# Hybrid state-space, short-convolution and cross-attention layer with top-4 mixture of experts

A Trainium2 kernel in raw Bass, and a series of changes to it. Each change is traced through the code, then its result is given.

The kernel runs 256 prompt tokens and 8 sample tokens through a state-space and short-convolution mixer, cross-attention and a top-4 mixture of experts, with activations held feature-major in SBUF. The sync queue streams weight chunks through a ring of four slots, the pool queue moves states and caches, the tensor engine fills PSUM banks, and the scalar and vector engines empty them. Before the expert loop, bank order comes from `bank_filled` and the two emptied counters. The expert loop takes a pair of experts per iteration: gathered tokens go through bank[3] and bank[4] into `xg`, gate and up through bank[0] and bank[1], down through bank[2], and the scatter back into `moeT` through bank[6] and bank[7]. Counting semaphores such as `xg_ready`, `gu_read`, `dn_read` and `misc_read` order the engines there, with thresholds computed from the iteration index.

## The inputs

The reference program's inputs, by name, type and shape:

~~~text
x_prompt: float32 [1, 256, 1024]
x_sample: float32 [8, 1, 1024]
mem_prompt: float32 [1, 256, 1024]
state_ssm: float32 [1, 8, 16, 64, 128]
state_mamba_conv: float32 [1, 8, 3, 2048]
state_short_conv: float32 [1, 8, 2, 1024]
cache_mem_k: float32 [1, 8, 256, 4, 256]
cache_mem_v: float32 [1, 8, 256, 4, 256]
norm_mix: float32 [1, 1024]
w_in: float32 [1, 1024, 8208]
w_mconv: float32 [1, 4, 2048]
b_mconv: float32 [1, 2048]
dt_bias: float32 [1, 16]
a_log: float32 [1, 16]
d_skip: float32 [1, 16]
norm_ssm: float32 [1, 1024]
w_sconv: float32 [1, 3, 1024]
w_out: float32 [1, 1024, 1024]
norm_xattn: float32 [1, 1024]
norm_mem: float32 [1, 1024]
w_xq: float32 [1, 1024, 1024]
w_xk: float32 [1, 1024, 1024]
w_xv: float32 [1, 1024, 1024]
w_xo: float32 [1, 1024, 1024]
norm_moe: float32 [1, 1024]
w_router: float32 [1, 1024, 32]
b_router: float32 [1, 32]
w_gate_up: float32 [1, 32, 1024, 2048]
b_gate_up: float32 [1, 32, 2048]
w_down: float32 [1, 32, 1024, 1024]
b_down: float32 [1, 32, 1024]
norm_final: float32 [1024]
~~~

## The kernel

This version passes the check below. Parts that the changes do not touch are left out, as marked.

~~~python
from contextlib import ExitStack
import concourse.bass as bass
from concourse import mybir
F32 = mybir.dt.float32
I32 = mybir.dt.int32
ALU = mybir.AluOpType
ACT = mybir.ActivationFunctionType
AX = mybir.AxisListType
P = 128
D = 1024
KB = D // P
TP, TS = 256, 8
T = TP + TS
TILES = [(0, 128), (128, 128), (256, 8)]
H, HD, NST, G = 16, 64, 128, 4
CONV = 2048
XB = CONV // P
NM, XH = 256, 4
E, CAP, LIMIT, ALPHA = 32, 64, 7.0, 1.702
PAIRS, MAXP = E // 2, -(-T // CAP)
SLOTS, CW = 4, 512
EPS = 1e-6
A_, D_ = "act", "dve"
PLAN = [("par", 2, A_), ("mst", 1, A_), ("sst", 1, A_), ("xT", 8, A_), ("memT", 4, A_),
# ... lines 25 to 36 left out
JOB, WHO = {}, []
# ... lines 38 to 40 left out
def emptied_before(i, who):
    return sum(1 for w in WHO[:i] if w == who)
class Steps:
    def __init__(self, eng, sem):
        self.eng, self.sem, self.n, self.off = eng, sem, 0, 0
    def __call__(self, ins):
        self.n += 1
        ins.then_inc(self.sem, 1)
        self.eng.wait_ge(self.sem, self.off + self.n)
def build(nc, a, outs):
    with ExitStack() as ctx:
        def sb(name, shape, dt=F32):
            return ctx.enter_context(nc.sbuf_tensor(name, shape, dt))
        def sem(name):
            return ctx.enter_context(nc.semaphore(name))
        bank = [ctx.enter_context(nc.psum_tensor(f"bank{i}", [P, 512], F32)) for i in range(8)]
# ... lines 57 to 76 left out
        XBC, Z, GA, SCC, SCV, SCB, GB = 0, 16, 24, 32, 40, 48, 56
# ... lines 78 to 125 left out
        def cut(n):
            at[0] += n
            return moe[:, at[0] - n:at[0]]
# ... lines 129 to 151 left out
        def pcol(i):
            return par[:, i // P, i % P:i % P + 1]
        MW, MB_, SW, NSSM, NMIX, NXA, NMEM, NMOE, NFIN = 0, 64, 80, 104, 112, 120, 128, 136, 144
# ... lines 155 to 175 left out
        S = {n: sem(n) for n in names}
        def filled(eng, name, k=0):
            i = JOB[name] + k
            eng.wait_ge(bank_filled, i + 1)
            return bank[i % 8]
        def emptied(eng, name, k=0):
            i = JOB[name] + k
            eng.wait_ge(act_emptied if WHO[i] == A_ else dve_emptied, emptied_before(i + 1, WHO[i]))
        def free_bank(pe, name, k=0):
            i = JOB[name] + k
            if i >= 8:
                w = WHO[i - 8]
                pe.wait_ge(act_emptied if w == A_ else dve_emptied, emptied_before(i - 7, w))
            return bank[i % 8]
        block = ctx.enter_context(nc.Block())
        def wcols(w, c0):
            return w[0].rearrange("(k p) n -> p k n", p=P)[:, :, c0:c0 + CW]
# ... lines 193 to 203 left out
        NCH = len(chunks)
        CH = {"w_xk": 16, "w_xv": 18, "w_out": 20, "w_xq": 22, "k": 24, "v": 28, "w_xo": 32}
        assert NCH == 34
        def slot(i):
            return ring[:, i % SLOTS]
        def chunk_in(eng, i):
            eng.wait_ge(slot_full[i % SLOTS], 16 * (i // SLOTS + 1))
            return slot(i)
        wgu = a["w_gate_up"][0].rearrange("e (k p) n -> e p k n", p=P)
        wdn = a["w_down"][0].rearrange("e (k p) n -> e p k n", p=P)
        def moe_chunk(pair, j):
            if j < 8:
                return wgu[bass.ds(pair * 2 + j // 4, 1), :, :, (j % 4) * CW:(j % 4 + 1) * CW].rearrange(
                    "e p k n -> (e p) k n")
            return wdn[bass.ds(pair * 2 + (j - 8) // 2, 1), :, :, (j % 2) * CW:(j % 2 + 1) * CW].rearrange(
                "e p k n -> (e p) k n")
        @block.sync
        def _(sp):
            sp.dma_start(xtokin[:, 0:2, :], a["x_prompt"][0].rearrange("(t p) n -> p t n", p=P)).then_inc(x_in, 16)
            sp.dma_start(xtokin[0:TS, 2, :], a["x_sample"].rearrange("b s n -> (b s) n")).then_inc(x_in, 16)
            for i, (src, _) in enumerate(chunks):
                if i >= SLOTS:
# ... lines 226 to 240 left out
            def rest(it, pair):
                for j in range(SLOTS, 12):
                    sp.wait_ge(S["chunk_done"], it * 12 + (j - 3))
                    sp.dma_start(slot(NCH + j), moe_chunk(pair, j)).then_inc(slot_full[(NCH + j) % SLOTS], 16)
# ... lines 245 to 250 left out
            for j in range(SLOTS, 12):
                sp.wait_ge(S["chunk_done"], n * (12 * PAIRS) + (12 * (PAIRS - 1) + j - 3))
                e = E - 2 + (j // 4 if j < 8 else (j - 8) // 2)
                src = wgu[e] if j < 8 else wdn[e]
# ... lines 255 to 258 left out
            emptied(sp, "yT", 5)
            sp.dma_start(outs[1].rearrange("b s n -> (b s) n"), yout[0:TS, 2, :]).then_inc(S["y_out"], 16)
            sp.wait_ge(S["y_out"], 32)
        @block.gpsimd
        def _(pool):
# ... lines 264 to 280 left out
            emptied(pool, "fin", 1)
            pool.dma_start(outs[2][0, 0].rearrange("(x y) p n -> (y p) x n", y=2), finst).then_inc(S["fin_out"], 16)
            sin = a["state_ssm"][0].rearrange("b (x y) p n -> b (y p) x n", y=2)
            sout = outs[7][0].rearrange("b (x y) p n -> b (y p) x n", y=2)
            pool.wait_ge(S["state_free"], 1)
            for b in range(TS + 2):
                if b >= 2:
                    pool.wait_ge(S["state_new"], b - 1)
                    pool.dma_start(sout[b - 2], sst[:, b % 2]).then_inc(state_out[b % 2], 16)
                    pool.wait_ge(state_out[b % 2], 16 * (b // 2))
                if b < TS:
                    if b >= 2:
                        emptied(pool, "bcs", 2 * b - 3)
                    pool.dma_start(sst[:, b % 2], sin[b]).then_inc(state_in[b % 2], 16)
            emptied(pool, "kp", 3)
            pool.dma_start(outs[5][0, 0].rearrange("(m p) h d -> p m (h d)", p=P), ktok).then_inc(S["kv_out"], 16)
            emptied(pool, "vp", 3)
            pool.dma_start(outs[6][0, 0].rearrange("(m p) h d -> p m (h d)", p=P), vtok).then_inc(S["kv_out"], 16)
            pool.wait_ge(S["kv_out"], 32)
            pool.wait_ge(S["fin_out"], 16)
            pool.wait_ge(S["rows_out"], 64)
            pool.wait_ge(S["copy_out"], 32)
        @block.scalar
        def _(s):
            st = Steps(s, act_step)
            def copy(out, in_, scale=1.0):
                return s.activation(out, in_, ACT.Copy, scale=scale)
            def done(ins):
                return ins.then_inc(act_emptied, 1)
            rows = [(0, 0, "w_mconv", 64), (0, 64, "b_mconv", 16), (0, 80, "w_sconv", 24), (0, 104, "norm_ssm", 8),
                    (0, 112, "norm_mix", 8), (0, 120, "norm_xattn", 8), (1, 0, "norm_mem", 8),
# ... lines 312 to 360 left out
            def root(name, out, n, div=D):
                b = filled(s, name)
                done(s.activation(out, b[:, 0:n], ACT.Sqrt, bias=eps[:, 0:1], scale=1.0 / div))
# ... lines 364 to 372 left out
            def proj_blocks(n0, groups):
                base = JOB["proj"] + n0
                with s.Fori(0, groups) as g:
                    for j in range(8):
                        s.wait_ge(bank_filled, g * 8 + (base + j + 1))
                        copy(projT[:, bass.ds(g * 8 + (n0 + j), 1), :].rearrange("p a n -> p (a n)"),
                             bank[(base + j) % 8][:, 0:T]).then_inc(act_emptied, 1)
# ... lines 380 to 397 left out
            s.wait_ge(S["acum_read"], 1)
            s.activation(small[:, 64:112], small[:, 64:112], ACT.Exp).then_inc(S["dw_exp"], 1)
            for c in range(2):
                b = filled(s, f"btok{c}")
# ... lines 402 to 435 left out
            for g in range(G):
                b = filled(s, "gn", g)
                done(s.activation(rgrp[:, g, :], b[:, 0:T], ACT.Sqrt, bias=eps[:, 0:1], scale=1.0 / 256))
            def square_h():
                s.activation(sqh, hT[:], ACT.Square).then_inc(S["h_squared"], 1)
# ... lines 441 to 446 left out
            for t in range(2):
                for hh in range(2):
# ... lines 449 to 451 left out
                    for h in range(2):
                        j = 8 * t + 2 * hh + h
                        ins = s.activation(pr[:, t, 2 * hh + h, :], b[:, h * 256:h * 256 + 256], ACT.Exp,
                                           bias=small[:, j:j + 1], accum_out=small[:, 16 + j:17 + j])
                        if h == 0:
                            st(ins)
                    done(ins)
            for h in range(4):
                b = filled(s, "pT", h)
                done(copy(pT[:, h], b[:, :].rearrange("p (m t) -> p m t", m=2)))
            for k in range(4):
                b = filled(s, "o", k)
                done(copy(oT[:, 2 * k:2 * k + 2, 0:TP], b[:, :].rearrange("p (a t) -> p a t", a=2)))
            emptied(s, "sT")
            s.activation(sP, sP, ACT.Exp, bias=small[0:32, 32:33], accum_out=small[0:32, 33:34]).then_inc(S["s_exp"], 1)
            b = filled(s, "sP")
            done(copy(sPT, b[:, 0:64].rearrange("p (m c) -> p m c", m=2)))
            for i in range(4):
                b = filled(s, "so", i)
                done(copy(oT[:, :, TP + 2 * i:TP + 2 * i + 2].rearrange("p k b -> p b k"),
                          b[:, 0:16].rearrange("p (b k) -> p b k", b=2)))
            emptied(s, "xo", 7)
            square_h()
            root("h2ss", rinv[:], T)
            s.wait_ge(S["lg_ready"], 1)
            s.activation(gts, gts, ACT.Exp).then_inc(S["lg_exp"], 1)
            for t, (_, n) in enumerate(TILES):
                for k in range(2):
                    b = filled(s, "xtok", 2 * t + k)
                    done(copy(xtok[0:n, t, 512 * k:512 * k + 512], b[0:n, :]))
            def gathered(n):
                s.wait_ge(S["xg_full"], n)
                for k in range(2):
                    copy(xg[:, 4 * k:4 * k + 4, :], bank[3 + k][:, :].rearrange("p (a n) -> p a n", a=4))\
                        .then_inc(S["xg_ready"], 1)
            gathered(1)
            s.wait_ge(S["passes_ready"], 1)
            n = s.value_load(npass[0:1, 0:1], min_val=0, max_val=MAXP - 1)
            with s.Fori(0, n * PAIRS + PAIRS) as it:
                for e in range(2):
                    s.wait_ge(S["bias_gate"], it * 2 + (e + 1))
                    s.activation(sig, gate, ACT.Sigmoid, scale=ALPHA).then_inc(S["sig_ready"], 1)
                gathered(it + 2)
            s.wait_ge(S["moe_summed"], 1)
            square_h()
            root("fss", rinv[:], T)
            for t, (_, n) in enumerate(TILES):
                for k in range(2):
                    b = filled(s, "yT", 2 * t + k)
                    done(copy(yout[0:n, t, 512 * k:512 * k + 512], b[0:n, :]))
        @block.vector
        def _(v):
            st = Steps(v, dve_step)
            def done(ins):
                return ins.then_inc(dve_emptied, 1)
            def bc(x, n):
                return x.unsqueeze(2).to_broadcast([x.shape[0], x.shape[1], n])
            st(v.memset(small[:], 0.0))
            st(v.memset(dts[:], 0.0))
            v.memset(eps[:], EPS).then_inc(S["consts_set"], 1)
            def norm(name, dst, src, r, n, gain, out):
                emptied(v, name)
                st(v.reciprocal(r, r))
                for k in range(KB):
                    v.scalar_tensor_tensor(out=dst[:, k, 0:n], in0=src[:, k, 0:n], scalar=pcol(gain + k), in1=r,
                                           op0=ALU.mult, op1=ALU.mult).then_inc(S[out], 1)
            norm("xss", xnT, hT, rinv[:], T, NMIX, "x_normed")
            norm("mss", mnT, mnT, small[:, 0:NM], NM, NMEM, "mem_normed")
            v.wait_ge(S["mem_normed"], 8)
            v.wait_ge(small_in, 112)
            b = filled(v, "dt")
            st(v.tensor_tensor(out=dts[:, 0, 0:2], in0=b[:, 0:32].rearrange("p (t h) -> p t h", t=2),
                               in1=dtb[:].unsqueeze(1).to_broadcast([P, 2, H]), op=ALU.add))
            done(v.tensor_tensor(out=dts[0:TS, 0, 2], in0=b[0:TS, 32:48], in1=dtb[0:TS, :], op=ALU.add))
            emptied(v, "dt")
            v.scalar_tensor_tensor(out=dts[:, 1], in0=dts[:, 0], scalar=-1.0, in1=dts[:, 0], op0=ALU.mult, op1=ALU.max).then_inc(S["dt_abs"], 1)
# ... lines 528 to 544 left out
            def blk_of(buf, i, c0, c1):
                return buf[:, bass.ds(i, 1), c0:c1].rearrange("p a n -> p (a n)")
            def weight(i):
                return par[:, 0, bass.ds(i, 1)]
# ... lines 549 to 562 left out
            for k in range(3):
# ... lines 564 to 566 left out
                if k < 2:
                    st(ins)
            ins.then_inc(S["convolved"], 1)
            emptied(v, "proj", 47)
            v.tensor_tensor(out=projT[:, SCC:SCC + 8, :], in0=projT[:, SCC:SCC + 8, :],
# ... lines 572 to 603 left out
            def heads(x, n):
                return x.rearrange("p (h n) -> p h n", h=n)
# ... lines 606 to 644 left out
            v.memset(tmp[:, 8:16], 0.0).then_inc(S["state_free"], 1)
            xs_s = conv[:, 0:8, TP:T]
            b = filled(v, "dec")
            st(v.tensor_tensor(out=dtx, in0=xs_s, in1=b[:, 0:64].rearrange("p (h s) -> p h s", h=8), op=ALU.mult))
            done(v.tensor_copy(dec, b[:, 64:128].rearrange("p (h s) -> p h s", h=8)))
            v.wait_ge(S["dec_ready"], 1)
            def by_group(x):
                return x.rearrange("p (g y) n -> p g y n", y=2)
            def rows_of(b):
                return b[:, :].rearrange("p (g n) -> p g n", g=G).unsqueeze(2).to_broadcast([P, G, 2, P])
            for i in range(TS):
                s_ = sst[:, i % 2]
                v.wait_ge(state_in[i % 2], 16 * (i // 2 + 1))
# ... lines 658 to 665 left out
                emptied(v, "bcs", 2 * i + 1)
                st(v.tensor_reduce(yT[:, :, TP + i], prod, AX.X, ALU.add))
            st(v.tensor_tensor(out=dtx, in0=xs_s, in1=bc(dsk[:, :], TS), op=ALU.mult))
            v.tensor_tensor(out=yT[:, :, TP:T], in0=yT[:, :, TP:T], in1=dtx, op=ALU.add).then_inc(S["scratch_free"], 1)
            v.wait_ge(S["scratch_free"], 1)
            v.wait_ge(S["z_silu"], 1)
# ... lines 672 to 681 left out
            def add_to_h(name):
                for k in range(KB):
                    b = filled(v, name, k)
                    done(v.tensor_tensor(out=hT[:, k, :], in0=b[:, 0:T], in1=hT[:, k, :], op=ALU.add))
                emptied(v, name, 7)
            add_to_h("wo")
            norm("h1ss", xnT, hT, rinv[:], T, NXA, "xn_ready")
            for n in range(4):
                t, hh = n // 2, n % 2
                j = 8 * t + 2 * hh
                b = filled(v, "att", n)
                v.tensor_reduce(small[:, j:j + 2], b[:, :].rearrange("p (h m) -> p h m", h=2), AX.X, ALU.max,
                                negate=True).then_inc(S["att_max"], 1)
            for t in range(2):
                emptied(v, "att", 2 * t + 1)
                r = small[:, 16 + 8 * t:20 + 8 * t]
                st(v.reciprocal(r, r))
                v.tensor_tensor(out=pr[:, t], in0=pr[:, t], in1=bc(r, 256), op=ALU.mult).then_inc(S["probs_ready"], 1)
            for u in range(2):
                v.wait_ge(state_out[u], 16 * (TS // 2))
            for i in range(TS):
                keys = chunk_in(v, CH["k"] + i // 2).rearrange("p (b m n) c -> p b m (n c)", b=2, m=2)
                for hh in range(2):
                    b = filled(v, "qb", 2 * i + hh)
                    for h in range(2):
                        for m in range(2):
                            c = m * 32 + i * 4 + 2 * hh + h
                            ins = v.tensor_tensor_reduce(junk, keys[:, i % 2, m, (2 * hh + h) * 256:(2 * hh + h + 1) * 256],
                                                         b[:, h * 256:h * 256 + 256], 1.0, 0.0, ALU.mult, ALU.add,
                                                         scs[:, c:c + 1])
                            if h + m < 2:
                                st(ins)
                    done(ins)
                    emptied(v, "qb", 2 * i + hh)
            b = filled(v, "sT")
            st(v.tensor_reduce(small[0:32, 32:33], b[0:32, 0:256], AX.X, ALU.max, negate=True))
            done(v.tensor_copy(sP, b[0:32, 0:256]))
            v.wait_ge(S["s_exp"], 1)
            st(v.reciprocal(small[0:32, 33:34], small[0:32, 33:34]))
            v.tensor_scalar(sP, sP, small[0:32, 33:34], None, ALU.mult).then_inc(S["s_probs"], 1)
            add_to_h("xo")
            norm("h2ss", xnT, hT, rinv[:], T, NMOE, "xn_ready")
            v.wait_ge(S["kv_out"], 32)
            v.wait_ge(S["fin_out"], 16)
            st(v.memset(gts, 0.0))
            st(v.memset(eqm, 0.0))
            st(v.memset(msk, 0.0))
            st(v.memset(zer, 0.0))
            b = filled(v, "rt")
            for t, (_, n) in enumerate(TILES):
                ins = v.tensor_tensor(out=lg[0:n, t], in0=b[0:n, t * E:t * E + E], in1=brt[0:n, :], op=ALU.add)
            done(ins)
            emptied(v, "rt")
            for t, (_, n) in enumerate(TILES):
                l, tp = lg[0:n, t], top[0:n, t]
                st(v.max(tp, l))
                st(v.tensor_scalar(gts[0:n, t], l, tp[:, 0:1], None, ALU.subtract))
            v.memset(top[:, 2, 4:8], 0.0).then_inc(S["lg_ready"], 1)
            v.wait_ge(S["lg_ready"], 1)
            for t, (_, n) in enumerate(TILES):
                l, tp, nd = lg[0:n, t], top[0:n, t], need[0:n, t:t + 1]
                st(v.tensor_scalar(msk[0:n, t], l, tp[:, 3:4], None, ALU.is_gt))
                st(v.tensor_scalar(eqm[0:n, t], l, tp[:, 3:4], None, ALU.is_equal))
                st(v.tensor_reduce(nd, msk[0:n, t], AX.X, ALU.add))
                st(v.tensor_scalar(nd, nd, -1.0, 4.0, ALU.mult, ALU.add))
                st(v.tensor_tensor_scan(cum[0:n, t], eqm[0:n, t], zer[0:n, :], 0.0, ALU.add, ALU.add))
                st(v.tensor_scalar(cum[0:n, t], cum[0:n, t], nd, None, ALU.is_le))
                st(v.tensor_tensor(out=eqm[0:n, t], in0=eqm[0:n, t], in1=cum[0:n, t], op=ALU.mult))
                ins = v.tensor_tensor(out=msk[0:n, t], in0=msk[0:n, t], in1=eqm[0:n, t], op=ALU.add)
                if t < 2:
                    st(ins)
            ins.then_inc(S["mask_ready"], 1)
            v.wait_ge(S["mask_ready"], 1)
            v.wait_ge(S["lg_exp"], 1)
            st(v.tensor_tensor(out=gts, in0=gts, in1=msk, op=ALU.mult))
            for t, (_, n) in enumerate(TILES):
                nd = need[0:n, 4 + t:5 + t]
                st(v.tensor_reduce(nd, gts[0:n, t], AX.X, ALU.add))
                st(v.reciprocal(nd, nd))
                st(v.tensor_scalar(gts[0:n, t], gts[0:n, t], nd, None, ALU.mult))
            b = filled(v, "rank")
            for t, (_, n) in enumerate(TILES):
                st(v.scalar_tensor_tensor(out=eqm[0:n, t], in0=b[0:n, t * E:t * E + E], scalar=1.0, in1=msk[0:n, t],
                                          op0=ALU.add, op1=ALU.mult))
            done(v.tensor_reduce(small[0:1, 0:1], b[0:1, 3 * E:4 * E], AX.X, ALU.max))
            for p in range(MAXP + 1):
                st(v.tensor_scalar(rkp[:, :, p * E:p * E + E], eqm, -1.0 - CAP * p, None, ALU.add))
            emptied(v, "rank")
            st(v.tensor_scalar(small[0:1, 1:2], small[0:1, 0:1], float(CAP), None, ALU.is_gt))
            for p in range(2, MAXP):
                st(v.scalar_tensor_tensor(out=small[0:1, 1:2], in0=small[0:1, 0:1], scalar=float(CAP * p),
                                          in1=small[0:1, 1:2], op0=ALU.is_gt, op1=ALU.add))
            v.tensor_copy(npass[0:1, 0:1], small[0:1, 1:2]).then_inc(S["passes_ready"], 1)
            def select(it, gated):
                dst = selG if gated else selT
                for t, (_, n) in enumerate(TILES):
                    for j in range(2):
                        g = gts[0:n, t, bass.ds((it % PAIRS) * 2 + j, 1)] if gated else None
                        ins = v.tensor_scalar(dst[0:n, t, j * CAP:j * CAP + CAP], iota[0:n, :],
                                              rkp[0:n, t, bass.ds(it * 2 + j, 1)], g,
                                              ALU.is_equal, ALU.mult if gated else ALU.bypass)
                ins.then_inc(S["selg_ready" if gated else "sel_ready"], 1)
            v.memset(moeT[:, 0:4], 0.0).then_inc(S["gu_read"], 1)
            v.memset(moeT[:, 4:8], 0.0).then_inc(S["misc_read"], 1)
            v.wait_ge(S["consts_set"], 2)
            select(0, False)
            v.wait_ge(S["gu_read"], 1)
            v.wait_ge(S["misc_read"], 1)
            v.wait_ge(S["passes_ready"], 1)
            n = v.value_load(npass[0:1, 0:1], min_val=0, max_val=MAXP - 1)
            n0 = st.n
            def eight(b):
                return b[:, :].rearrange("p (j n) -> p j n", j=8)
            with v.Fori(0, n * PAIRS + PAIRS) as it:
                st.n, st.off = n0, it * 6
                pair = it % PAIRS
                for e in range(2):
                    v.wait_ge(S["chunk_done"], it * 12 + (4 * e + 2))
                    v.tensor_tensor(out=gate, in0=eight(bank[0]), in1=bc(bgu[:, bass.ds(pair * 32 + 16 * e, 8)], CAP),
                                    op=ALU.add).then_inc(S["gu_read"], 1)
                    v.wait_ge(S["gu_read"], it * 4 + (2 * e + 2))
                    v.tensor_scalar(gate, gate, LIMIT, None, ALU.min).then_inc(S["bias_gate"], 1)
                    v.wait_ge(S["chunk_done"], it * 12 + (4 * e + 4))
                    v.tensor_tensor(out=up, in0=eight(bank[1]), in1=bc(bgu[:, bass.ds(pair * 32 + (16 * e + 8), 8)], CAP),
                                    op=ALU.add).then_inc(S["gu_read"], 1)
                    v.wait_ge(S["gu_read"], it * 4 + (2 * e + 3))
                    st(v.tensor_scalar(up, up, LIMIT, -LIMIT, ALU.min, ALU.max))
                    v.wait_ge(S["bias_gate"], it * 2 + (e + 1))
                    st(v.scalar_tensor_tensor(out=up, in0=up, scalar=1.0, in1=gate, op0=ALU.add, op1=ALU.mult))
                    v.wait_ge(S["sig_ready"], it * 2 + (e + 1))
                    v.tensor_tensor(out=act[e], in0=up, in1=sig, op=ALU.mult).then_inc(S["h_act"], 1)
                    if e == 0:
                        v.wait_ge(S["xg_full"], it + 1)
                        select(it + 1, False)
                        select(it, True)
                for e in range(2):
                    v.wait_ge(S["chunk_done"], it * 12 + (10 + 2 * e))
                    v.tensor_tensor(out=ypT[:, :, e * CAP:e * CAP + CAP], in0=eight(bank[2]),
                                    in1=bc(bdn[:, bass.ds(pair * 16 + 8 * e, 8)], CAP), op=ALU.add)\
                        .then_inc(S["dn_read"], 1)
                for k in range(12):
                    b = bank[6 + k % 2]
                    v.wait_ge(S["misc_full"], it * 12 + (k + 1))
                    if k == 0:
                        ins = v.tensor_copy(gT[:, 0:P], b[:, 0:P])
                    elif k == 1:
                        ins = v.tensor_copy(gT[:, P:T], b[:, 0:T - P])
                    elif k < 4:
                        ins = v.tensor_copy(ytok[:, (k - 2) * 512:(k - 1) * 512], b[:, :])
                    else:
                        ins = v.tensor_tensor(out=moeT[:, k - 4, :], in0=b[:, 0:T], in1=moeT[:, k - 4, :], op=ALU.add)
                    ins.then_inc(S["misc_read"], 1)
                st(v.memset(zer, 0.0))
                st(v.memset(zer, 0.0))
            v.wait_ge(S["misc_read"], n * (12 * PAIRS) + (12 * PAIRS + 1))
            v.tensor_tensor(out=hT[:], in0=hT[:], in1=moeT, op=ALU.add).then_inc(S["moe_summed"], 1)
            v.wait_ge(S["moe_summed"], 1)
            norm("fss", xnT, hT, rinv[:], T, NFIN, "final_normed")
        @block.tensor
        def _(pe):
            last = [None]
            def mm(out, lhsT, rhs, start=True, stop=True):
                last[0] = pe.matmul(out, lhsT, rhs, start=start, stop=stop)
                return last[0]
            def close():
                last[0].then_inc(bank_filled, 1)
            def turn(out, in_):
                k = in_.shape[0]
                last[0] = pe.transpose(out, in_, ident[0:k, 0:k])
            pe.wait_ge(S["consts_set"], 2)
            pe.wait_ge(params_in, 16 * 11)
            for k in range(2):
                b = free_bank(pe, "par", k)
                for i in range(4):
                    if k == 0 and i == 1:
                        turn(b[:, i * P:i * P + 24], stage[0:24, i, :])
                    else:
                        turn(b[:, i * P:i * P + P], stage[:, 4 * k + i, :])
                close()
            pe.wait_ge(conv_in, 32)
            b = free_bank(pe, "mst")
            for i in range(XB):
                turn(b[:, i * 24:i * 24 + 24], mstate[:, i // 2, (i % 2) * P:(i % 2) * P + P])
            close()
            b = free_bank(pe, "sst")
            for i in range(KB):
                turn(b[:, i * 16:i * 16 + 16], sstate[:, i // 2, (i % 2) * P:(i % 2) * P + P])
            close()
            pe.wait_ge(x_in, 32)
            for k in range(KB):
                b = free_bank(pe, "xT", k)
                for t, (c, n) in enumerate(TILES):
                    turn(b[:, c:c + n], xtokin[0:n, t, k * P:k * P + P])
                close()
            pe.wait_ge(mem_in, 32)
            for k in range(4):
                b = free_bank(pe, "memT", k)
                for i in range(2):
                    for t in range(2):
                        turn(b[:, i * 256 + t * P:i * 256 + t * P + P], memv[t][:, k, i * P:i * P + P])
                close()
            def sum_squares(name, sq, n):
                b = free_bank(pe, name)
                for k in range(KB):
                    mm(b[:, 0:n], ones[:], sq[:, k, 0:n], k == 0, k == KB - 1)
                close()
# ... lines 888 to 900 left out
            with pe.Fori(0, 4) as it:
                for j in range(16):
                    if j % 4 == 0:
                        pe.wait_ge(slot_full[j // 4], it * 16 + 16)
                    if base + j - 8 == JOB["dt"]:
                        emptied(pe, "dt")
                    pe.wait_ge(act_emptied, it * 16 + (emptied_before(base + j - 7, A_) if j < 8 else before + j - 7))
                    for k in range(KB):
                        mm(bank[(base + j) % 8][:, 0:T], ring[:, j // 4, k, (j % 4) * P:(j % 4) * P + P], xnT[:, k, :],
                           k == 0, k == KB - 1)
                    close()
            def project(name, chunk, rhs):
                n = rhs.shape[2]
                for j in range(KB):
                    if j % 4 == 0:
                        w = chunk_in(pe, chunk + j // 4)
                    b = free_bank(pe, name, j)
                    for k in range(KB):
                        mm(b[:, 0:n], w[:, k, (j % 4) * P:(j % 4) * P + P], rhs[:, k, :], k == 0, k == KB - 1)
                    close()
# ... lines 921 to 1057 left out
            for i in range(TS):
                for hh in range(2):
                    b = free_bank(pe, "qb", 2 * i + hh)
                    for k in range(4):
                        mm(b[:, k * P:k * P + P], qT[:, 4 * hh + k, TP + i:TP + i + 1].to_broadcast([P, P]), ident[:])
                    close()
            emptied(pe, "qb", 15)
            b = free_bank(pe, "sT")
            for m in range(2):
                turn(b[0:32, m * P:m * P + P], scs[:, m * 32:m * 32 + 32])
            close()
            pe.wait_ge(S["s_probs"], 1)
            b = free_bank(pe, "sP")
            for m in range(2):
                turn(b[:, m * 32:m * 32 + 32], sP[:, m * P:m * P + P])
            close()
            emptied(pe, "sP")
# ... lines 1075 to 1089 left out
            b = free_bank(pe, "rt")
            for t, (c, n) in enumerate(TILES):
                for k in range(KB):
                    mm(b[0:n, t * E:t * E + E], xnT[:, k, c:c + n], wrt[:, k, :], k == 0, k == KB - 1)
            close()
            pe.wait_ge(S["mask_ready"], 1)
            b = free_bank(pe, "rank")
            for t, (_, n) in enumerate(TILES):
                for u in range(t):
                    mm(b[0:n, t * E:t * E + E], ones[:, 0:n], msk[:, u], u == 0, False)
                mm(b[0:n, t * E:t * E + E], ustr[0:n, 0:n], msk[0:n, t], t == 0, True)
            for t, (_, n) in enumerate(TILES):
                mm(b[:, 3 * E:4 * E], ones[0:n, :], msk[0:n, t], t == 0, t == 2)
            close()
            for t, (c, n) in enumerate(TILES):
                for k in range(2):
                    b = free_bank(pe, "xtok", 2 * t + k)
                    for i in range(4):
                        turn(b[0:n, i * P:i * P + P], xnT[:, 4 * k + i, c:c + n])
                    close()
            emptied(pe, "xtok", 5)
            emptied(pe, "rank")
            def gather(n):
                pe.wait_ge(S["sel_ready"], n)
                pe.wait_ge(S["xg_ready"], n * 2 - 2)
                for k in range(KB):
                    for t, (_, r) in enumerate(TILES):
                        mm(bank[3 + k // 4][:, (k % 4) * P:(k % 4) * P + P], xtok[0:r, t, k * P:k * P + P],
                           selT[0:r, t, :], t == 0, t == 2)
                last[0].then_inc(S["xg_full"], 1)
            gather(1)
            pe.wait_ge(S["passes_ready"], 1)
            n = pe.value_load(npass[0:1, 0:1], min_val=0, max_val=MAXP - 1)
            with pe.Fori(0, n * PAIRS + PAIRS) as it:
                pe.wait_ge(S["xg_ready"], it * 2 + 2)
                for j in range(12):
                    c = NCH + j
                    w = slot(c)
                    pe.wait_ge(slot_full[c % SLOTS], it * 48 + 16 * (c // SLOTS + 1))
                    if j < 8:
                        e, half, b = j // 4, j % 2, bank[(j % 4) // 2]
                        if half == 0:
                            pe.wait_ge(S["gu_read"], it * 4 + j // 2)
                        rhs = xg[:, :, e * CAP:e * CAP + CAP]
                    else:
                        e, half, b = (j - 8) // 2, j % 2, bank[2]
                        if half == 0:
                            pe.wait_ge(S["h_act"], it * 2 + (e + 1))
                            pe.wait_ge(S["dn_read"], it * 2 + e)
                        rhs = act[e]
                    for i in range(4):
                        c0 = (4 * half + i) * CAP
                        for k in range(KB):
                            mm(b[:, c0:c0 + CAP], w[:, k, i * P:i * P + P], rhs[:, k, :], k == 0, k == KB - 1)
                    last[0].then_inc(S["chunk_done"], 1)
                gather(it + 2)
                def misc(k):
                    pe.wait_ge(S["misc_read"], it * 12 + k)
                    return bank[6 + k % 2]
                pe.wait_ge(S["selg_ready"], it + 1)
                b = misc(0)
                turn(b[:, 0:P], selG[:, 0, :])
                last[0].then_inc(S["misc_full"], 1)
                b = misc(1)
                turn(b[:, 0:P], selG[:, 1, :])
                turn(b[:, P:P + TS], selG[0:TS, 2, :])
                last[0].then_inc(S["misc_full"], 1)
                pe.wait_ge(S["dn_read"], it * 2 + 2)
                for k in range(2):
                    b = misc(2 + k)
                    for i in range(4):
                        turn(b[:, i * P:i * P + P], ypT[:, 4 * k + i, :])
                    last[0].then_inc(S["misc_full"], 1)
                pe.wait_ge(S["misc_read"], it * 12 + 5)
                for k in range(KB):
                    b = misc(4 + k)
                    mm(b[:, 0:T], ytok[:, k * P:k * P + P], gT)
                    last[0].then_inc(S["misc_full"], 1)
            pe.wait_ge(S["h_squared"], 3)
            sum_squares("fss", sqh, T)
            pe.wait_ge(S["final_normed"], 8)
            for t, (c, n) in enumerate(TILES):
                for k in range(2):
                    b = free_bank(pe, "yT", 2 * t + k)
                    for i in range(4):
                        turn(b[0:n, i * P:i * P + P], xnT[:, 4 * k + i, c:c + n])
                    close()
_INS = ["x_prompt", "x_sample", "mem_prompt", "state_ssm", "state_mamba_conv", "state_short_conv",
        "cache_mem_k", "cache_mem_v", "norm_mix", "w_in", "w_mconv", "b_mconv", "dt_bias", "a_log", "d_skip",
        "norm_ssm", "w_sconv", "w_out", "norm_xattn", "norm_mem", "w_xq", "w_xk", "w_xv", "w_xo", "norm_moe",
        "w_router", "b_router", "w_gate_up", "b_gate_up", "w_down", "b_down", "norm_final"]
_OUTS = [(1, 256, 1024), (8, 1, 1024), (1, 1, 16, 64, 128), (1, 1, 3, 2048), (1, 1, 2, 1024),
         (1, 1, 256, 4, 256), (1, 1, 256, 4, 256), (1, 8, 16, 64, 128), (1, 8, 3, 2048), (1, 8, 2, 1024)]
def kernel(**inputs):
# ... lines 1184 to 1189 left out
    for name in _INS:
        x = _np.ascontiguousarray(inputs[name])
        arrays[f"in_{name}"] = x
        args[name] = nc.dram_tensor(f"in_{name}", x.shape, _mybir.dt.from_np(x.dtype), kind="ExternalInput").ap()
    outs = [nc.dram_tensor(f"out_{i}", shape, _mybir.dt.float32, kind="ExternalOutput").ap()
            for i, shape in enumerate(_OUTS)]
    build(nc, args, outs)
    r = _run(nc, [arrays], core_ids=[0])
    return tuple(r.results[0][f"out_{i}"] for i in range(len(_OUTS)))
~~~

## The check

Each version is built for the chip and then run in the instruction-level simulator with its race detector on. The run must end, and the outputs must be finite and agree with the reference within bounds. A version can fail by a data race (a PSUM bank conflict among them), a semaphore race, a deadlock, NaN or inf, wrong values, a read of memory that it has not written, or a refusal by the build. The simulator fills memory that was never written with NaN and refuses most reads of bytes that still belong to an earlier tile.

## Change 1, to the kernel above

~~~diff
--- before.py
+++ after.py
@@ -484,6 +484,8 @@
                 for k in range(2):
                     copy(xg[:, 4 * k:4 * k + 4, :], bank[3 + k][:, :].rearrange("p (a n) -> p a n", a=4))\
                         .then_inc(S["xg_ready"], 1)
+            for k in range(2):
+                s.activation(small[:, 300 + k:301 + k], eps[:], ACT.Copy).then_inc(S["xg_ready"], 1)
             gathered(1)
             s.wait_ge(S["passes_ready"], 1)
             n = s.value_load(npass[0:1, 0:1], min_val=0, max_val=MAXP - 1)
@@ -781,12 +783,12 @@
                                               rkp[0:n, t, bass.ds(it * 2 + j, 1)], g,
                                               ALU.is_equal, ALU.mult if gated else ALU.bypass)
                 ins.then_inc(S["selg_ready" if gated else "sel_ready"], 1)
-            v.memset(moeT[:, 0:4], 0.0).then_inc(S["gu_read"], 1)
-            v.memset(moeT[:, 4:8], 0.0).then_inc(S["misc_read"], 1)
+            for k, name in enumerate(("gu_read", "gu_read", "dn_read", "misc_read", "misc_read")):
+                v.memset(moeT[:, 2 * k:2 * k + 2] if k < 4 else zer, 0.0).then_inc(S[name], 1)
             v.wait_ge(S["consts_set"], 2)
             select(0, False)
-            v.wait_ge(S["gu_read"], 1)
-            v.wait_ge(S["misc_read"], 1)
+            for name, k in (("gu_read", 2), ("dn_read", 1), ("misc_read", 2)):
+                v.wait_ge(S[name], k)
             v.wait_ge(S["passes_ready"], 1)
             n = v.value_load(npass[0:1, 0:1], min_val=0, max_val=MAXP - 1)
             n0 = st.n
@@ -799,12 +801,12 @@
                     v.wait_ge(S["chunk_done"], it * 12 + (4 * e + 2))
                     v.tensor_tensor(out=gate, in0=eight(bank[0]), in1=bc(bgu[:, bass.ds(pair * 32 + 16 * e, 8)], CAP),
                                     op=ALU.add).then_inc(S["gu_read"], 1)
-                    v.wait_ge(S["gu_read"], it * 4 + (2 * e + 2))
+                    v.wait_ge(S["gu_read"], it * 4 + (2 * e + 3))
                     v.tensor_scalar(gate, gate, LIMIT, None, ALU.min).then_inc(S["bias_gate"], 1)
                     v.wait_ge(S["chunk_done"], it * 12 + (4 * e + 4))
                     v.tensor_tensor(out=up, in0=eight(bank[1]), in1=bc(bgu[:, bass.ds(pair * 32 + (16 * e + 8), 8)], CAP),
                                     op=ALU.add).then_inc(S["gu_read"], 1)
-                    v.wait_ge(S["gu_read"], it * 4 + (2 * e + 3))
+                    v.wait_ge(S["gu_read"], it * 4 + (2 * e + 4))
                     st(v.tensor_scalar(up, up, LIMIT, -LIMIT, ALU.min, ALU.max))
                     v.wait_ge(S["bias_gate"], it * 2 + (e + 1))
                     st(v.scalar_tensor_tensor(out=up, in0=up, scalar=1.0, in1=gate, op0=ALU.add, op1=ALU.mult))
@@ -833,7 +835,7 @@
                     ins.then_inc(S["misc_read"], 1)
                 st(v.memset(zer, 0.0))
                 st(v.memset(zer, 0.0))
-            v.wait_ge(S["misc_read"], n * (12 * PAIRS) + (12 * PAIRS + 1))
+            v.wait_ge(S["misc_read"], n * (12 * PAIRS) + (12 * PAIRS + 2))
             v.tensor_tensor(out=hT[:], in0=hT[:], in1=moeT, op=ALU.add).then_inc(S["moe_summed"], 1)
             v.wait_ge(S["moe_summed"], 1)
             norm("fss", xnT, hT, rinv[:], T, NFIN, "final_normed")
@@ -1121,7 +1123,7 @@
             pe.wait_ge(S["passes_ready"], 1)
             n = pe.value_load(npass[0:1, 0:1], min_val=0, max_val=MAXP - 1)
             with pe.Fori(0, n * PAIRS + PAIRS) as it:
-                pe.wait_ge(S["xg_ready"], it * 2 + 2)
+                pe.wait_ge(S["xg_ready"], it * 2 + 4)
                 for j in range(12):
                     c = NCH + j
                     w = slot(c)
@@ -1129,13 +1131,13 @@
                     if j < 8:
                         e, half, b = j // 4, j % 2, bank[(j % 4) // 2]
                         if half == 0:
-                            pe.wait_ge(S["gu_read"], it * 4 + j // 2)
+                            pe.wait_ge(S["gu_read"], it * 4 + (j // 2 + 1))
                         rhs = xg[:, :, e * CAP:e * CAP + CAP]
                     else:
                         e, half, b = (j - 8) // 2, j % 2, bank[2]
                         if half == 0:
                             pe.wait_ge(S["h_act"], it * 2 + (e + 1))
-                            pe.wait_ge(S["dn_read"], it * 2 + e)
+                            pe.wait_ge(S["dn_read"], it * 2 + (e + 1))
                         rhs = act[e]
                     for i in range(4):
                         c0 = (4 * half + i) * CAP
@@ -1144,7 +1146,7 @@
                     last[0].then_inc(S["chunk_done"], 1)
                 gather(it + 2)
                 def misc(k):
-                    pe.wait_ge(S["misc_read"], it * 12 + k)
+                    pe.wait_ge(S["misc_read"], it * 12 + (k + 1))
                     return bank[6 + k % 2]
                 pe.wait_ge(S["selg_ready"], it + 1)
                 b = misc(0)
@@ -1154,13 +1156,13 @@
                 turn(b[:, 0:P], selG[:, 1, :])
                 turn(b[:, P:P + TS], selG[0:TS, 2, :])
                 last[0].then_inc(S["misc_full"], 1)
-                pe.wait_ge(S["dn_read"], it * 2 + 2)
+                pe.wait_ge(S["dn_read"], it * 2 + 3)
                 for k in range(2):
                     b = misc(2 + k)
                     for i in range(4):
                         turn(b[:, i * P:i * P + P], ypT[:, 4 * k + i, :])
                     last[0].then_inc(S["misc_full"], 1)
-                pe.wait_ge(S["misc_read"], it * 12 + 5)
+                pe.wait_ge(S["misc_read"], it * 12 + 6)
                 for k in range(KB):
                     b = misc(4 + k)
                     mm(b[:, 0:T], ytok[:, k * P:k * P + P], gT)
~~~

The change adds initial increments to xg_ready, gu_read, dn_read and misc_read and raises most waits on these semaphores to match, leaving gather's wait at n * 2 - 2. Two things are to be checked: whether every raised wait equals the new initial increments plus the writes or reads it must follow, and whether gather rewrites bank[3] and bank[4] only after gathered has copied their previous contents.

The five memsets leave `gu_read` at 2, `dn_read` at 1 and `misc_read` at 2, where the kernel had 1, 0 and 1. The gate and up adds then raise `gu_read` to it*4 + 2e + 3 and it*4 + 2e + 4, the two vector waits. Chunk 0 must follow the previous iteration's last gate add, 2 + (it-1)*4 + 3 = it*4 + 1, which `it * 4 + (j // 2 + 1)` gives. The `ypT` adds end at it*2 + 2 and it*2 + 3. `misc(k)` must follow read k-2, count it*12 + k + 1, and four copies make it*12 + 6. Each raised wait is exact.

Two small copies bring `xg_ready` to 2, and `gathered(m)` brings it to 2m + 2. The wait in `gather(it + 2)` is it*2 + 2, which `gathered(it)`, or for it = 0 the small copies alone, already reaches. Its iteration, however, opens with `pe.wait_ge(S["xg_ready"], it * 2 + 4)`, the count of `gathered(it + 1)`, so bank[3] and bank[4] have been copied. `gather(1)` has no earlier gathered contents to protect.

Verdict: it passes the check.

Result: the version passed the check.

## Change 2, to the kernel above

~~~diff
--- before.py
+++ after.py
@@ -823,9 +823,9 @@
                     b = bank[6 + k % 2]
                     v.wait_ge(S["misc_full"], it * 12 + (k + 1))
                     if k == 0:
-                        ins = v.tensor_copy(gT[:, 0:P], b[:, 0:P])
+                        ins = v.tensor_copy(gT[:, 0:TP], b[:, 0:TP])
                     elif k == 1:
-                        ins = v.tensor_copy(gT[:, P:T], b[:, 0:T - P])
+                        ins = v.tensor_copy(gT[:, TP:T], b[:, 0:TS])
                     elif k < 4:
                         ins = v.tensor_copy(ytok[:, (k - 2) * 512:(k - 1) * 512], b[:, :])
                     else:
@@ -1148,11 +1148,11 @@
                     return bank[6 + k % 2]
                 pe.wait_ge(S["selg_ready"], it + 1)
                 b = misc(0)
-                turn(b[:, 0:P], selG[:, 0, :])
+                for t in range(2):
+                    turn(b[:, t * P:t * P + P], selG[:, t, :])
                 last[0].then_inc(S["misc_full"], 1)
                 b = misc(1)
-                turn(b[:, 0:P], selG[:, 1, :])
-                turn(b[:, P:P + TS], selG[0:TS, 2, :])
+                turn(b[:, 0:TS], selG[0:TS, 2, :])
                 last[0].then_inc(S["misc_full"], 1)
                 pe.wait_ge(S["dn_read"], it * 2 + 2)
                 for k in range(2):
~~~

The change transposes the first two token tiles of selG into one bank and the 8-row tile into the next, and moves the boundary between the two gT copies to TP. Two things are to be checked: whether the two copies fill each gT column from the bank columns that hold its transpose, and whether misc_full and misc_read still count one fill and one read per bank.

`misc(0)` returns bank[6], and the loop over `t` transposes `selG[:, 0, :]` into columns 0 to 127 and `selG[:, 1, :]` into columns 128 to 255, within the bank's 512. The first copy moves `b[:, 0:TP]`, 256 columns, so gT column c comes from bank column c. `misc(1)` returns bank[7], whose columns 0 to 7 take the 8-row tile, and the second copy moves them to `gT[:, TP:T]`, columns 256 to 263. All 264 columns are filled once, each from its own token.

`last[0]` is the second transpose when the first `misc_full` increment is attached. Matmuls complete in program order on the tensor engine, so that one increment announces both transposes. Bank[7] gets one transpose and one increment, and each vector copy still ends in `ins.then_inc(S["misc_read"], 1)`. Twelve fills and twelve reads per iteration remain. The wider first copy still waits for a fill that stands behind the previous iteration's matmuls on gT, so it overwrites no column in use.

Verdict: it passes the check.

Result: the version passed the check.

## Change 3, on top of change 1

~~~diff
--- before.py
+++ after.py
@@ -835,7 +835,7 @@
                     ins.then_inc(S["misc_read"], 1)
                 st(v.memset(zer, 0.0))
                 st(v.memset(zer, 0.0))
-            v.wait_ge(S["misc_read"], n * (12 * PAIRS) + (12 * PAIRS + 2))
+            v.wait_ge(S["misc_read"], n * (12 * PAIRS) + (12 * PAIRS + 1))
             v.tensor_tensor(out=hT[:], in0=hT[:], in1=moeT, op=ALU.add).then_inc(S["moe_summed"], 1)
             v.wait_ge(S["moe_summed"], 1)
             norm("fss", xnT, hT, rinv[:], T, NFIN, "final_normed")
@@ -1113,7 +1113,7 @@
             emptied(pe, "rank")
             def gather(n):
                 pe.wait_ge(S["sel_ready"], n)
-                pe.wait_ge(S["xg_ready"], n * 2 - 2)
+                pe.wait_ge(S["xg_ready"], n * 2)
                 for k in range(KB):
                     for t, (_, r) in enumerate(TILES):
                         mm(bank[3 + k // 4][:, (k % 4) * P:(k % 4) * P + P], xtok[0:r, t, k * P:k * P + P],
~~~

The change lowers the vector engine's misc_read wait after the loop by one and raises gather's xg_ready wait to n * 2. Two things are to be checked: whether the last add into moeT is known to be complete before the add into hT reads moeT, and whether gather's wait is met by increments that do not depend on that same gather.

After the loop `misc_read` stands at 2 + 12 * PAIRS * (n + 1). The lowered wait asks for one less, so by itself it does not cover the last add, k = 11, into `moeT[:, k - 4, :]`. Between that add and the wait stand two `st(v.memset(zer, 0.0))`, and `Steps` waits for the increment of each. An iteration has six steps and `st.off` is it*6, so these counts are exact. The Trainium skill, "VectorE: DVE Perf Modes", states that a semaphore or one intervening vector op removes the stale read between vector ops. Two completed ops lie between here, so `moeT` is whole when the add into `hT` reads it.

`gather(1)` now waits for 2, which the two small copies ahead of `gathered(1)` supply. `gather(it + 2)` waits for it*2 + 4. The initial 2 plus two copies from each of `gathered(1)` to `gathered(it + 1)` make it*2 + 4. The last of those waits for `xg_full` at it + 1, from the preceding gather, so no wait depends on its own gather.

Verdict: it passes the check.

Result: the version passed the check.

## Change 4, on top of change 1

~~~diff
--- before.py
+++ after.py
@@ -801,12 +801,12 @@
                     v.wait_ge(S["chunk_done"], it * 12 + (4 * e + 2))
                     v.tensor_tensor(out=gate, in0=eight(bank[0]), in1=bc(bgu[:, bass.ds(pair * 32 + 16 * e, 8)], CAP),
                                     op=ALU.add).then_inc(S["gu_read"], 1)
-                    v.wait_ge(S["gu_read"], it * 4 + (2 * e + 3))
+                    v.wait_ge(S["gu_read"], it * 4 + (2 * e + 2))
                     v.tensor_scalar(gate, gate, LIMIT, None, ALU.min).then_inc(S["bias_gate"], 1)
                     v.wait_ge(S["chunk_done"], it * 12 + (4 * e + 4))
                     v.tensor_tensor(out=up, in0=eight(bank[1]), in1=bc(bgu[:, bass.ds(pair * 32 + (16 * e + 8), 8)], CAP),
                                     op=ALU.add).then_inc(S["gu_read"], 1)
-                    v.wait_ge(S["gu_read"], it * 4 + (2 * e + 4))
+                    v.wait_ge(S["gu_read"], it * 4 + (2 * e + 3))
                     st(v.tensor_scalar(up, up, LIMIT, -LIMIT, ALU.min, ALU.max))
                     v.wait_ge(S["bias_gate"], it * 2 + (e + 1))
                     st(v.scalar_tensor_tensor(out=up, in0=up, scalar=1.0, in1=gate, op0=ALU.add, op1=ALU.mult))
@@ -1113,7 +1113,7 @@
             emptied(pe, "rank")
             def gather(n):
                 pe.wait_ge(S["sel_ready"], n)
-                pe.wait_ge(S["xg_ready"], n * 2 - 2)
+                pe.wait_ge(S["xg_ready"], n * 2)
                 for k in range(KB):
                     for t, (_, r) in enumerate(TILES):
                         mm(bank[3 + k // 4][:, (k % 4) * P:(k % 4) * P + P], xtok[0:r, t, k * P:k * P + P],
~~~

The change lowers by one the vector engine's two gu_read waits that follow the bias adds into gate and up, and raises gather's xg_ready wait to n * 2. Two things are to be checked: whether each gu_read wait requires the increment of the add just before it, so that the clamp reads finished data, and whether gather's wait can be met before that gather runs.

`gu_read` is 2 before the loop, and the gate add of half e raises it to it*4 + 2e + 3. The wait after that add is now it*4 + 2e + 2. In iteration 0 with e = 0 this is 2, which the memsets alone supply, so it passes while the add is still in flight. `v.tensor_scalar(gate, gate, LIMIT, None, ALU.min)` then reads the `gate` that the add is writing. Issue order does not cover this: the Trainium skill, "VectorE: DVE Perf Modes", states that the drain between vector ops does not make a same-engine read-after-write safe and reports stale tails. This is a data race on `gate`. The wait after the add into `up`, it*4 + 2e + 3, is met by the gate add's increment alone, so that clamp has the same fault. It follows later in the iteration, so `gate` breaks first.

`gather(1)` waits for 2, supplied by the two small copies ahead of `gathered(1)`. `gather(it + 2)` waits for it*2 + 4, reached by `gathered(it + 1)`, which waits for the preceding gather and not for this one. That place holds.

Verdict: it fails with a data race.

Result: the version failed with a data race.

~~~text
RaceCondition: Single-core race (core 0)
READ(projT) without proper synchronization with prior op WRITE(projT) which is DVE instruction #505, but this READ is only synchronized with DVE instructions through #504.
Prior Instruction I-1923 : DVE TensorTensor out=[dt.float32@projT_set+4864:[[16896, 128], [1, 512]]] in=[dt.float32@bank0_set:[[512, 128], [1, 512]], dt.float32@par_set:R[DVE_tmp_1932][[1024, 128], [1, 8], [0, 64]]] op=AluOpType.add  update:S[gu_read]++1
[cut]
~~~

## Change 5, on top of change 1

~~~diff
--- before.py
+++ after.py
@@ -1113,7 +1113,7 @@
             emptied(pe, "rank")
             def gather(n):
                 pe.wait_ge(S["sel_ready"], n)
-                pe.wait_ge(S["xg_ready"], n * 2 - 2)
+                pe.wait_ge(S["xg_ready"], n * 2)
                 for k in range(KB):
                     for t, (_, r) in enumerate(TILES):
                         mm(bank[3 + k // 4][:, (k % 4) * P:(k % 4) * P + P], xtok[0:r, t, k * P:k * P + P],
~~~

The change raises the xg_ready wait in gather from n * 2 - 2 to n * 2. Two things are to be checked: whether gather(1) can have its wait met by the increments issued before gathered(1), and whether gather(it + 2) waits for exactly the copies that empty bank[3] and bank[4], without needing a copy that itself waits for that gather.

The scalar engine issues two copies from `eps`, each incrementing `xg_ready`, ahead of `gathered(1)` and its `s.wait_ge(S["xg_full"], n)`. `gather(1)` now asks for 1 * 2 = 2, exactly those two. In the scalar stream they follow the `xtok` copies, whose banks the tensor engine fills before it reaches `gather(1)`. Their increments therefore arrive without anything from `gather(1)`, and its wait is met.

`gather(it + 2)` asks for it*2 + 4. The initial 2 plus two increments from each of `gathered(1)` to `gathered(it + 1)` add up to 2 + 2(it + 1) = it*2 + 4. The last two belong to the copies that empty bank[3] and bank[4] of what `gather(it + 1)` wrote. Those copies wait for `xg_full` at it + 1, which `gather(it + 1)` supplies earlier in the tensor stream. `gathered(it + 2)` would raise the count to it*2 + 6, so it is not needed. The iteration already opened with `pe.wait_ge(S["xg_ready"], it * 2 + 4)`, so the wait closes no circle.

Verdict: it passes the check.

Result: the version passed the check.

## Change 6, on top of change 5

~~~diff
--- before.py
+++ after.py
@@ -1146,7 +1146,7 @@
                     last[0].then_inc(S["chunk_done"], 1)
                 gather(it + 2)
                 def misc(k):
-                    pe.wait_ge(S["misc_read"], it * 12 + (k + 1))
+                    pe.wait_ge(S["misc_read"], it * 12 + k)
                     return bank[6 + k % 2]
                 pe.wait_ge(S["selg_ready"], it + 1)
                 b = misc(0)
~~~

The change lowers the misc_read wait in misc by one, from it * 12 + (k + 1) to it * 12 + k, with the initial increments unchanged. Two things are to be checked: whether the vector engine's previous read of bank[6 + k % 2] is complete before the tensor engine rewrites that bank, and whether the same holds for misc(0) and misc(1) across iterations.

The memsets leave `misc_read` at 2, and vector read k of an iteration raises it to 2 + it*12 + k + 1. `misc(k)` rewrites the bank of read k-2, so it needs it*12 + k + 1, but it asks for it*12 + k. In iteration 0 `misc(2)` asks for 2, which the memsets alone give. The tensor engine reaches it after `dn_read` at 3, and the `ypT` adds behind that count stand ahead of read 0 in the vector queue. Its four `ypT` transposes can thus enter bank[6] while `v.tensor_copy(gT[:, 0:P], b[:, 0:P])` still has to read it. The Trainium skill, "PSUM — Partial Sum Buffer", states that a tensor write and a vector read in one bank and quadrant collide, whichever bytes they touch.

`misc(0)` and `misc(1)` ask for it*12 and it*12 + 1, each one short of the previous iteration's reads 10 and 11. `pe.wait_ge(S["selg_ready"], it + 1)` precedes them, and `select(it, True)` follows those reads and two stepped memsets in the vector stream. That place holds, and the first conflict is at bank[6] in `misc(2)`.

Verdict: it fails with a data race.

Result: the version failed with a data race.

~~~text
PsumBankConflict: PSUM bank conflict (core 0): DVE READ(bank6) and the earlier PE WRITE(bank6) both use PSUM bank 6, partitions 0-31, and nothing orders them: the earlier instruction is PE instruction #1916 and engine DVE is only synchronized with PE instructions through #1910. Two engines may not access one 2048-byte PSUM bank within the same 32-partition quadrant at the same time, reads included and whether or not their bytes overlap (here partitions 0-127 on PE and 0-127 on DVE): the bank is one single-ported RAM per partition and the hardware does not arbitrate. On trn2 the NEFF runs to completion and NRT reports TRAINIUM_NC_ERROR_TYPE_PSUM_COLLISION (NRT_EXEC_COMPLETED_WITH_ERR, code 1004), a colliding read can return corrupted data and a colliding Activation or DVE write is mostly dropped; measured for every pairing of a PE write, an Activation read or write and a DVE read or write in one block, clean across quadrants and across banks. Order the two with a semaphore wait, or put them on different banks. (neuron-cc's scheduler fences such pairs, in a pass concourse does not run; Tile serializes the accesses to each PSUM bank.)
[cut]
~~~
